# A change to a kernel

A Trainium2 kernel in raw Bass. Each change is traced through the code before it is run; then its result is given, and at the end why.

## The inputs

From the reference program:

~~~python
D_MODEL = 2048
BATCH = 1
SEQ = 512
DEPTH = 2
W_CONV = D_MODEL // 2
HEAD_DIM = 64
N_Q_HEADS = (D_MODEL // 2) // HEAD_DIM
N_KV_HEADS = N_Q_HEADS // 4
GQA_GROUP = N_Q_HEADS // N_KV_HEADS
W_ATT = N_Q_HEADS * HEAD_DIM
W_KV = N_KV_HEADS * HEAD_DIM
W_MIX = W_CONV + W_ATT
IN_SPLITS = [W_CONV, W_CONV, W_CONV, W_ATT, W_KV, W_KV, W_ATT]
W_IN = sum(IN_SPLITS)
CONV_WIDTH = 31
CONV_PAD = CONV_WIDTH // 2
WINDOW = 128
BLK = 128
NUM_BUCKETS = 32
MAX_DISTANCE = 128
PLE_DIM = 256
EPS = 1e-6
NEG = -1e30
DEPTH_2 = 1
N_MIXERS = 3
NORM_EPS = 1e-6
NEG_INF = -1e30
TINY = 1e-30
Q_BLOCK = 128
N_BUCKETS = 32
BUCKET_MAX_DIST = 2048
N_BIAS_HEADS = 16
LRU_WIDTH = D_MODEL
LRU_BLOCKS = 8
LRU_BLOCK_W = LRU_WIDTH // LRU_BLOCKS
CONV_W = 4
LRU_C = 8.0
DIL_PATTERNS = ((128, 1), (512, 4), (2048, 16))
N_DIL = len(DIL_PATTERNS)
DIL_HEADS = 16
DIL_HEAD_DIM = 64
DIL_WIDTH = DIL_HEADS * DIL_HEAD_DIM
DIL_IN_COLS = N_DIL * 3 * DIL_WIDTH + DIL_WIDTH
NSA_HEADS = 16
WIN = 512
def setup_inputs(seed=0):
    out = dict(first_inputs(seed))
    for name, value in second_inputs(seed + 1).items():
        if name != "x":
            out[name + "_2"] = value
    return out
def setup_inputs(seed=0):
    import zlib
    import numpy as np
    out = dict(_drawn_inputs(seed))
    spreads = {}
    factors = {'norm_g': 5.199,
     'conv_b': 3.633,
     'cln_g': 6.242,
     'cln_b': 6.936,
     'sink': 8.0,
     'pe_g': 15.867,
     'a_b_r_2': 40.429,
     'a_b_i_2': 8.0,
     'a_conv_b_2': 2.743}
    for name, (base, spread) in spreads.items():
        noise = np.random.default_rng([zlib.crc32(name.encode()), seed]).standard_normal(out[name].shape)
        drawn = base * np.exp(spread * noise) if base else spread * noise
        out[name] = jnp.asarray(drawn.astype(out[name].dtype))
    for name, factor in factors.items():
        out[name] = (out[name] * factor).astype(out[name].dtype)
    return out
~~~

## The kernel

This version passes the check below. Parts that the changes do not touch are left out, as marked.

~~~python
import concourse.bass as bass
from concourse import mybir
from contextlib import ExitStack, contextmanager
D = 2048
S = 512
P = 128
NT = D // P
DEPTH = 2
WC = D // 2
CT = WC // P
DH = 64
HQ, HKV, GQ = 16, 4, 4
TAPS = 31
MID = TAPS // 2
BLK = 128
NB = S // BLK
# ... lines 17 to 23 left out
RING = 4
A_U, KV_U, Z_U, OUT_U, PE_U, PG_U = 48, 8, 32, 32, 4, 32
A0 = 0
KV0 = A0 + A_U
Z0 = KV0 + KV_U
# ... lines 29 to 34 left out
B0 = DEPTH * LAYER_U
# ... lines 36 to 41 left out
N_KV, N_Z, N_OUT, N_PG, LAYER_N = 24, 28, 44, 60, 76
NB0 = DEPTH * LAYER_N
PAIRS = HQ // 2 * NB
# ... lines 45 to 48 left out
LV_W = V_CW + CT * TAPS
W_FG, W_PRE, W_POST, W_CB, W_BR, W_BI, W_LAM, W_CW = (16 * i for i in range(8))
W_NORM = W_CW + NT * TAPS2
V2_W = W_NORM + (DEPTH + 1) * NT
A_STEPS = TAPS + 4
LAYER_STEPS = CT * A_STEPS + 200
class Steps:
    def __init__(self, eng, sem):
        self.eng, self.sem, self.base, self.n = eng, sem, 0, 0
# ... lines 58 to 63 left out
    def loop(self, lo, hi, per):
        base, n = self.base, self.n
        with self.eng.Fori(lo, hi) as i:
            self.base, self.n = base + (i * per + (n - lo * per) if per else n), 0
            yield i
            assert self.n == per, (self.n, per)
        self.base, self.n = base, n + per * (hi - lo)
def pair_of(n):
    t, b = n // NB, n % NB
    lo, hi = max(0, b - 1), min(NB, b + 2)
    return t, b, t // GQ, lo, hi - lo
def build(nc, x, pin, lvec, vec2, relb, onehot, band, eye, w, out):
# ... lines 76 to 78 left out
    with ctx:
        def sb(name, cols, dt=F):
            return ctx.enter_context(nc.sbuf_tensor(name, [P, cols], dt))
        def sem(name):
            return ctx.enter_context(nc.semaphore(name))
        def tl(buf, t):
            return buf[:, bass.ds(t * S, S)]
        H = sb("H", NT * S)
        AR = 0
        PT = 2
        VT, KT, QT = 4, 6, 8
# ... lines 90 to 95 left out
        Y = sb("Y", NT * S)
        a2 = sb("a2", 6 * S)
        T = sb("T", 6 * S)
        acc = sb("acc", S)
        rs = sb("rs", S)
        ident = sb("ident", P)
        ones = sb("ones", P)
        lv = sb("lv", LV_W)
        v2 = sb("v2", V2_W)
        der = sb("der", 3 * NT)
        sm = sb("sm", 3 * 12)
        eps = sb("eps", 1)
        praw = a2[:, 0:PK * S]
        XCH0, XCL0, XCH1, XCL1 = (nc.alloc_sbuf_tensor_at(n, [P, 2 * S], R32, offset=nc.lookup_mloc(H).addr + (XC + 2 * i) * S * 4)
                                  for i, n in enumerate(("XCH0", "XCL0", "XCH1", "XCL1")))
        XCH, XCL = (XCH0, XCH1), (XCL0, XCL1)
        PH, PL = (nc.alloc_sbuf_tensor_at(n, [P, PK * S], R32, offset=nc.lookup_mloc(a2).addr + (1 + i) * PK * S * 4)
                  for i, n in enumerate(("PH", "PL")))
        banks = [ctx.enter_context(nc.psum_tensor(n, [P, S], F))
                 for n in ("acc0", "acc1", "att", "stat", "sc0", "sc1", "tr0", "tr1")]
# ... lines 116 to 125 stand in the diff
        line_dram = nc.dram_tensor("bias_line", [HQ, S], F)
        bias_dram = nc.dram_tensor("bias_band", [HQ, P, 3 * BLK], F).ap()
        raw_in = [sem(f"raw_in{s}") for s in range(RING)]
# ... lines 129 to 134 stand in the diff
        ident_in = sem("ident_in")
        relb_in = sem("relb_in")
        lv_in = sem("lv_in")
        line_out = sem("line_out")
        bias_in = sem("bias_in")
        p_in = sem("p_in")
        out_sent = sem("out_sent")
        tile_out = sem("tile_out")
        h_ready = sem("h_ready")
        hsq_ready = sem("hsq_ready")
        hsum_ready = sem("hsum_ready")
# ... lines 146 to 154 left out
        line_mm = sem("line_mm")
        line_ready = sem("line_ready")
# ... lines 157 to 204 left out
        def _(sp):
            def load(v, s):
                sp.dma_start(raw[:, s * UW:(s + 1) * UW],
                             w[bass.ds(v, 1)].rearrange("a p n -> (a p) n")).then_inc(raw_in[s], 16)
            def units(first, lo, hi, order=(0, 1, 2, 3)):
                with sp.Fori(0, (hi - lo) // RING) as i:
                    for s in range(RING):
                        sp.wait_ge(wl_ready, first + (i * RING + (lo + s + 1)))
                        load(first + (i * RING + (lo + order[s] + RING)), s)
            def pair_units(first, lo, hi):
# ... lines 215 to 264 stand in the diff
                    units(u0, Z0 + NB * (t - 1), Z0 + NB * t if t < CT - 1 else OUT0 - RING)
# ... lines 266 to 273 stand in the diff
                pair_units(u0, OUT0 + 8, PE0 - RING)
                units(u0, PE0 - RING, PG0 + 12)
                for c in range(4):
                    sp.wait_ge(h_ready, ly * NT + 4 * (c + 1))
                    h_dma(c, True)
                    if c < 2:
                        units(u0, PG0 + 12 + 8 * c, PG0 + 20 + 8 * c)
                    elif c == 2:
                        pair_units(u0, LAYER_U - RING, LAYER_U)
# ... lines 283 to 289 stand in the diff
                load(RG0 + n // GROUP_U * GROUP_U + gate_order(n // GROUP_U)[n % GROUP_U], n % RING)
            pair_units(B0, WO0 - RING - B0, WO0 - B0)
# ... lines 292 to 298 stand in the diff
            pair_units(B0, WP0 - B0, WG0 - B0)
            units(B0, WG0 - B0, UNITS - B0 - RING)
            for lo, hi in ((0, 4), (4, 8), (8, 12), (12, 14), (14, 15), (15, 16)):
                sp.wait_ge(o_ready, hi)
                sp.dma_start(out[:, lo * S:hi * S], H[:, lo * S:hi * S]).then_inc(out_sent, 16)
            sp.wait_ge(out_sent, 6 * 16)
        @block.gpsimd
        def _(pool):
            def lows(lo, hi):
                with pool.Fori(lo // RING, hi // RING) as i:
                    for s in range(RING):
                        pool.wait_ge(wh_ready, i * RING + (s + 1))
                        c = slice(s * UW, (s + 1) * UW)
# ... lines 312 to 315 left out
        def _(act):
            def high(s):
                c = slice(s * UW, (s + 1) * UW)
                act.activation(WH[:, c], raw[:, c], ACT.Copy).then_inc(wh_ready, 1)
            def prep(first, v):
                act.wait_ge(raw_in[v % RING], first * (16 // RING) + 16 * (v // RING + 2))
                act.wait_ge(w_used, first + (v + 1))
                high(v % RING)
            def prep_loop(first, lo, n, i, per):
                act.wait_ge(raw_in[n % RING], first * (16 // RING) + (i * (16 * per // RING) + 16 * ((lo + n) // RING + 2)))
                act.wait_ge(w_used, first + (i * per + (lo + n + 1)))
                high(n % RING)
            def preps(first, lo, hi):
                with act.Fori(0, (hi - lo) // RING) as i:
                    for s in range(RING):
                        prep_loop(first, lo, s, i, RING)
            def xhigh(t, src, scale=1.0):
                act.activation(tl(XH, t), src, ACT.Copy, scale=scale).then_inc(xh_ready, 1)
            def root(dst, count, mean):
                act.wait_ge(stat_done, count)
# ... lines 336 to 348 stand in the diff
                    act.wait_ge(raw_in[2 + t], 16)
                    high(2 + t)
                if t >= 3:
                    act.wait_ge(hsum_ready, t - 2)
                act.activation(tl(T, 3 + t % 3), tl(H, t), ACT.Square).then_inc(hsq_ready, 1)
            act.wait_ge(norm_ready, 1)
            for ly in range(DEPTH):
                u0 = ly * LAYER_U
                n0 = ly * LAYER_N
                root(rs[:, :], ly * 4 + 1, 1.0 / D)
                with act.Fori(0, CT // 2) as i:
                    for h in range(2):
                        for k in range(6):
                            prep_loop(u0, A0, 6 * h + k, i, 12)
                            if k == 2:
                                act.wait_ge(tile_out, n0 + (i * 6 + (3 * h + 1 + 2)))
# ... lines 365 to 369 left out
                for t in range(CT):
# ... lines 371 to 373 left out
                    act.activation(tl(T, t % 2), tl(Y, t), ACT.Square).then_inc(ysq_ready, 1)
# ... lines 375 to 379 left out
                for j in range(2):
                    act.wait_ge(vtr_done, ly * 2 + (j + 1))
                    act.activation(H[:, VT * S:(VT + 2) * S].rearrange("p (t c) -> p t c", t=NB)[:, :, j * P:(j + 1) * P],
                                   TR[j][:, :].rearrange("p (t c) -> p t c", t=NB), ACT.Copy).then_inc(v_ready, 1)
                def exps(n):
                    st = sm[:, 12 * (n % 3):12 * (n % 3) + 12]
# ... lines 386 to 391 left out
                def probs_out(n):
# ... lines 393 to 396 left out
                    for hh in range(2):
                        act.wait_ge(tr_done, ly * (2 * PAIRS) + (2 * n + hh + 1))
                        act.activation(pt[:, 0:nk, hh, :], TR[hh][:, 0:nk * BLK].rearrange("p (k q) -> p k q", k=nk),
                                       ACT.Copy).then_inc(pt_ready, 1)
                for n, u in enumerate(UNIT_AT):
                    if u is not None:
                        if u == Z_U - 1:
                            act.wait_ge(w_used, u0 + OUT0)
                            for t in range(2):
                                xhigh(t, tl(Y, t))
                        else:
                            prep(u0, Z0 + u)
                        if u % 2 == 1:
                            j = u // 2
                            act.wait_ge(tile_out, n0 + (N_Z + j + 1 + 2))
# ... lines 412 to 416 left out
                    if u is not None and u % 2 == 0 and u // 2 < CT:
                        act.wait_ge(ln_ready, ly * CT + (u // 2 + 1))
                        act.activation(tl(T, 5), tl(Y, u // 2), ACT.Tanh).then_inc(ln_th, 1)
                prep(u0, OUT0 - 1)
                for t in range(2, NT):
                    act.wait_ge(y_ready, ly * NT + (t + 1))
                    xhigh(t, tl(Y, t))
                preps(u0, OUT0, OUT0 + 16)
                act.wait_ge(p_in, ly * 16 + 16)
                act.activation(PH[:, :], praw, ACT.Copy).then_inc(ph_ready, 1)
                preps(u0, OUT0 + 16, PE0)
                for t in range(NT):
# ... lines 429 to 432 left out
                    act.activation(tl(Y, t), FOUR[t % 4][:, :], ACT.Copy, scale=0.5).then_inc(e_out, 1)
                    if t == 0:
                        act.wait_ge(tile_out, n0 + (N_PG + 2))
                    xhigh(t, tl(H, t))
                act.wait_ge(e_out, ly * NT + NT)
                for t in range(NT):
# ... lines 439 to 442 left out
                    act.activation(tl(T, 2 + t % 2), tl(Y, t), ACT.Square).then_inc(esq_ready, 1)
                prep(u0, PG0 + 2)
                prep(u0, PG0 + 3)
                root(rs[:, :], ly * 4 + 4, 4.0 / D)
                def gate(t):
                    act.wait_ge(tile_out, n0 + (N_PG + t + 1 + 2))
                    act.activation(tl(T, t % 2), tl(T, t % 2), ACT.Tanh).then_inc(g_th, 1)
                def square(t):
                    act.wait_ge(h_ready, ly * NT + (t + 1))
                    act.wait_ge(hsum_ready, ly * NT + (NT + t - 1))
                    act.activation(tl(T, 2 + t % 2), tl(H, t), ACT.Square).then_inc(hsq_ready, 1)
                    if ly == DEPTH - 1:
# ... lines 455 to 478 left out
            def xc_high(g):
                for m in range(2):
                    act.wait_ge(xc_ready, 2 * g + m + 1)
                    act.activation(tl(XCH[g % 2], m), tl(Y, 2 * g + m), ACT.Copy).then_inc(xch_ready, 1)
            prep(B0, 0)
            act.wait_ge(fsum_ready, NT)
            root(tl(T, 5), DEPTH * 4 + 1, 1.0 / D)
            prep(B0, 1)
            act.wait_ge(fvar_ready, 1)
            act.activation(rs[:, :], tl(T, 4), ACT.Sqrt, bias=eps[:, 0:1], scale=1.0 / D).then_inc(root_ready, 1)
            prep(B0, 2)
            prep(B0, 3)
            preps(B0, 4, 16)
# ... lines 492 to 498 stand in the diff
            for g in range(GROUPS):
                k = RG0 - B0 + GROUP_U * g
                def gate_tanh(m):
                    act.wait_ge(tile_out, NB0 + 16 + 2 * g + m + 1 + 2)
                    act.activation(tl(T, 2 + m), tl(T, m), ACT.Tanh).then_inc(gt_th, 1)
                if g == 0:
# ... lines 505 to 532 left out
                if g == GROUPS - 1:
                    for t in range(UT):
                        xhigh(t, tl(Y, t))
                gate_tanh(1)
                prep(B0, k + 4)
            for t in range(UT, NT):
                act.wait_ge(y2_ready, t + 1)
                xhigh(t, tl(Y, t))
            def osquares(lo, hi):
                with act.Fori(lo, hi) as i:
                    for j in range(2):
# ... lines 544 to 546 left out
                        act.activation(tl(T, j), G[j][:, :], ACT.Square).then_inc(osq_ready, 1)
            for k in range(3):
                prep(B0, WO0 - B0 + k)
            for j in range(2):
# ... lines 551 to 553 left out
                act.activation(tl(T, j), SC[j][:, :], ACT.Square).then_inc(osq_ready, 1)
            osquares(1, 4)
            act.wait_ge(p_in, DEPTH * 16 + 16)
            act.activation(PH[:, :], praw, ACT.Copy).then_inc(ph_ready, 1)
            osquares(4, 8)
            def e_evict(t):
                if t % 4 == 3:
                    prep(B0, WP0 - B0 + t // 4)
                else:
                    act.wait_ge(e_done, DEPTH * 12 + (t // 4 * 3 + t % 4 + 1))
                if t == 4:
                    act.wait_ge(pl_ready, DEPTH + 1)
                if t >= 6:
                    act.wait_ge(h2_ready, t - 5)
                act.activation(e_tile(t), E_BANKS[t % 4][:, :], ACT.Copy, scale=0.5).then_inc(e_out, 1)
            def h2_high(t):
                act.wait_ge(h2_ready, t + 1)
                if t % 2 == 0:
                    xhigh(t, TR[t // 2 % 2][:, :])
                    act.activation(tl(H, t), TR[t // 2 % 2][:, :], ACT.Copy).then_inc(h_copied, 1)
# ... lines 574 to 576 left out
            root(N[:, :], DEPTH * 4 + 3, 1.0 / D)
# ... lines 578 to 584 left out
            def wgate(first, j, i=0):
                act.wait_ge(tile_out, i * 2 + (NB0 + 48 + first + j + 1 + 2))
# ... lines 587 to 600 left out
        def _(dve):
            chain = Steps(dve, dve_chain)
            did, settle = chain.did, chain.settle
            def col(v, c):
                return v[:, bass.ds(c, 1)]
            def stt(out_, in0, scalar, in1, op0, op1):
                return dve.scalar_tensor_tensor(out_, in0, scalar, in1, op0, op1)
            def xlow(t, src, count, scale=1.0):
                dve.wait_ge(xh_ready, count)
                stt(tl(XL, t), src, scale, tl(XH, t).bitcast(F), ALU.mult, ALU.subtract).then_inc(xl_ready, 1)
            def inv_rms(dst, count):
# ... lines 612 to 617 stand in the diff
            pre2 = v2[:, W_NORM + DEPTH * NT:W_NORM + (DEPTH + 1) * NT]
            dve.tensor_tensor(pre2, pre2, v2[:, W_PRE:W_PRE + NT], ALU.mult).then_inc(norm_ready, 1)
# ... lines 620 to 630 stand in the diff
                    dve.wait_ge(hsum_ready, t - 1)
                add = dve.tensor_tensor(part[:, :], part[:, :], tl(T, 3 + t % 3), ALU.add)
                if t < NT - 1:
                    add.then_inc(hsum_ready, 1)
                else:
                    did(add)
            settle()
            dve.wait_ge(hsum_ready, NT - 1)
            dve.tensor_tensor(acc[:, :], acc[:, :], rs[:, :], ALU.add).then_inc(hsum_ready, 1)
            dve.wait_ge(norm_ready, 1)
            for ly in range(DEPTH):
                u0 = ly * LAYER_U
                n0 = ly * LAYER_N
                x0 = ly * (3 * NT)
                def taken(n):
                    dve.wait_ge(w_used, u0 + n)
                inv_rms(rs[:, :], ly * 3 + 1)
                settle()
                did(dve.memset(VB[:, :], 0.0))
                with chain.loop(0, CT // 2, 2 * A_STEPS) as i:
                    for h in range(2):
                        t = i * 2 + h
                        u = i * 12 + 6 * h
                        n = i * 6 + 3 * h
# ... lines 655 to 663 stand in the diff
                        settle()
                        dve.wait_ge(lv_in, ly * 16 + 16)
                        wcol = lambda j: col(lv, t * TAPS + (V_CW + j))
                        did(dve.tensor_scalar(y, a[:, :], wcol(MID), col(lv, t + V_CB), ALU.mult, ALU.add))
                        c2 = tl(T, 3)
                        did(dve.tensor_scalar(c2[:, 1:S], a[:, 0:S - 1], wcol(MID - 1), None, ALU.mult))
                        did(dve.memset(c2[:, 0:1], 0.0))
                        side = [j for j in range(TAPS) if j not in (MID, MID - 1)]
                        for k, j in enumerate(side):
                            lo, hi = max(0, MID - j), min(S, S + MID - j)
                            dst = y if k % 2 == 0 else c2
                            settle(1)
                            did(stt(dst[:, lo:hi], a[:, lo + j - MID:hi + j - MID], wcol(j), dst[:, lo:hi],
# ... lines 677 to 685 stand in the diff
                        settle()
                        did(dve.tensor_tensor(VB[:, :], VB[:, :], y, ALU.add))
                settle()
                dve.tensor_copy(acc[:, :], VB[:, :]).then_inc(ysum_ready, 1)
                for j in range(2):
                    taken(KV0 + 2 * j + 2)
                    dve.tensor_tensor(tl(H, KT + j), G[j][:, :], rs[:, :], ALU.mult).then_inc(tile_out, 1)
# ... lines 693 to 696 left out
                for t in range(CT):
                    dve.tensor_tensor(tl(Y, t), tl(Y, t), tl(T, 4), ALU.subtract).then_inc(yc_ready, 1)
# ... lines 699 to 705 left out
                def values(j):
                    taken(KV0 + 4 + 2 * j + 2)
                    dve.tensor_tensor(tl(H, PT + j), G[j][:, :], rs[:, :], ALU.mult).then_inc(tile_out, 1)
# ... lines 709 to 711 left out
                def ln(t):
                    settle()
                    did(stt(tl(Y, t), tl(Y, t), lv[:, V_LG + t:V_LG + t + 1], tl(T, 4), ALU.mult, ALU.mult))
                    settle()
                    dve.tensor_scalar(tl(Y, t), tl(Y, t), lv[:, V_LB + t:V_LB + t + 1], 0.5, ALU.add,
                                      ALU.mult).then_inc(ln_ready, 1)
                def swish(t):
                    dve.wait_ge(ln_th, ly * CT + (t + 1))
                    did(stt(tl(Y, t), tl(T, 5), 1.0, tl(Y, t), ALU.add, ALU.mult))
                def stats(n):
                    return sm[:, 12 * (n % 3):12 * (n % 3) + 12]
                def scores(n):
                    t, b, _, lo, nk = pair_of(n)
# ... lines 725 to 729 left out
                    did(dve.tensor_copy(st[:, 4:6], lv[:, h0:h0 + 2]))
                    for hh in range(2):
                        off = 3 * S + (t % 2 * 2 + hh) * 3 * BLK + (BLK if b == 0 else 0)
                        dve.tensor_tensor_reduce(pbuf(n)[:, hh * 3 * BLK:hh * 3 * BLK + nk * BLK],
                                                 SC[hh][:, 0:nk * BLK], a2[:, off:off + nk * BLK], 1.0,
                                                 lv[:, h0 + hh:h0 + hh + 1],
# ... lines 736 to 751 left out
                def att_out(n):
                    t, b, _, _, _ = pair_of(n)
                    dve.wait_ge(pv_done, ly * PAIRS + (n + 1))
                    dve.tensor_copy(tl(H, QT + t)[:, b * BLK:(b + 1) * BLK], VB[:, 0:BLK]).then_inc(att_ready, 1)
                def silu(j):
                    dve.wait_ge(z_th, ly * NT + (j + 1))
                    did(stt(tl(T, j % 2), tl(T, 2 + j % 2), 1.0, tl(T, j % 2), ALU.add, ALU.mult))
                    if j >= CT:
                        dve.wait_ge(att_ready, ly * PAIRS + NB * (j - CT + 1))
                    settle()
                    dve.tensor_tensor(tl(Y, j), tl(Y, j) if j < CT else tl(H, QT + j - CT), tl(T, j % 2),
                                      ALU.mult).then_inc(y_ready, 1)
                for n, u in enumerate(UNIT_AT):
# ... lines 765 to 773 left out
                    if u is not None and u % 2 == 1:
# ... lines 775 to 777 left out
                        taken(Z0 + 2 * j + 2)
                        stt(tl(T, j % 2), G[j % 2][:, :], 0.5, rs[:, :], ALU.mult, ALU.mult).then_inc(tile_out, 1)
                    if 3 <= n < PAIRS + 3:
                        att_out(n - 3)
                for t in range(NT):
                    if t == 2:
                        silu(NT - 1)
                    xlow(t, tl(Y, t), x0 + (NT + t + 1))
# ... lines 786 to 792 stand in the diff
                    for j in range(4):
                        add_out(i, j)
                dve.wait_ge(ph_ready, ly + 1)
                dve.tensor_tensor(PL[:, :], praw, PH[:, :].bitcast(F), ALU.subtract).then_inc(pl_ready, 1)
                with chain.loop(2, 4, 0) as i:
                    for j in range(4):
                        add_out(i, j)
                dve.wait_ge(tile_out, n0 + (N_PG + 2))
                for t in range(NT):
                    xlow(t, tl(H, t), x0 + (2 * NT + t + 1))
                for t in range(NT):
                    dve.wait_ge(esq_ready, ly * NT + (t + 1))
                    if t == 0:
                        dve.tensor_copy(VB[:, :], tl(T, 2)).then_inc(esum_ready, 1)
                    else:
                        dve.wait_ge(esum_ready, ly * NT + t)
                        dst = VB if t < NT - 1 else acc
                        dve.tensor_tensor(dst[:, :], VB[:, :], tl(T, 2 + t % 2), ALU.add).then_inc(esum_ready, 1)
# ... lines 811 to 814 left out
                def scaled(t):
                    if t:
                        dve.wait_ge(h_ready, ly * NT + t)
                    did(stt(es[:, :], tl(Y, t), lv[:, V_PEG + t:V_PEG + t + 1], ers[:, :], ALU.mult, ALU.mult))
                def gated(t):
                    dve.wait_ge(g_th, ly * NT + (t + 1))
                    settle()
                    did(stt(es[:, :], tl(T, t % 2), 1.0, es[:, :], ALU.add, ALU.mult))
                    settle()
                    dve.tensor_tensor(tl(H, t), tl(H, t), es[:, :], ALU.add).then_inc(h_ready, 1)
                def sums(t):
                    dve.wait_ge(hsq_ready, ly * NT + (NT + t + 1))
                    if t == 0:
                        dve.tensor_copy(VB[:, :], tl(T, 2)).then_inc(hsum_ready, 1)
                    else:
                        dve.wait_ge(hsum_ready, ly * NT + (NT + t))
                        dst = VB if t < NT - 1 else acc
                        dve.tensor_tensor(dst[:, :], VB[:, :], tl(T, 2 + t % 2), ALU.add).then_inc(hsum_ready, 1)
                    if ly == DEPTH - 1:
# ... lines 834 to 840 left out
                def next_low(t):
                    xlow(t, tl(H, t), x0 + (3 * NT + t + 1), col(v2, ly * NT + (W_NORM + NT + t)))
# ... lines 843 to 845 left out
                did(dve.reciprocal(ers[:, :], rs[:, :]))
# ... lines 847 to 873 left out
            xb = DEPTH * 3 * NT
            rs1 = tl(T, 5)
            inv_rms(rs1, DEPTH * 3 + 1)
            settle()
            dve.wait_ge(stat_done, DEPTH * 4 + 2)
# ... lines 879 to 885 left out
            def conv_loop(lo, hi):
                with chain.loop(lo, hi, 4 * (TAPS2 - 1)) as i:
                    for j in range(4):
                        t = i * 4 + j
                        dve.wait_ge(w_used, i * 8 + (XB0 + (2 * j + 2 if j else 3)))
                        dve.tensor_tensor(tl(T, j % 2), QUAD[j][:, :], rs[:, :], ALU.mult).then_inc(tile_out, 1)
# ... lines 892 to 904 left out
            def xc_low(g):
                for m in range(2):
                    dve.wait_ge(xch_ready, 2 * g + m + 1)
                    dve.tensor_tensor(tl(XCL[g % 2], m), tl(Y, 2 * g + m), tl(XCH[g % 2], m).bitcast(F),
# ... lines 909 to 934 left out
            did(stt(p_, p_, 2.0, s_, ALU.mult, ALU.mult))
# ... lines 936 to 943 left out
            for g in range(GROUPS):
                y = lambda m: tl(Y, 2 * g + m)
                u = RG0 + GROUP_U * g
                def halved(m):
                    dve.wait_ge(w_used, u + (3 if m == 0 else 5))
                    stt(tl(T, m), G[m][:, :], 0.5, rs[:, :], ALU.mult, ALU.mult).then_inc(tile_out, 1)
                def silu(m):
                    dve.wait_ge(gt_th, 2 * g + m + 1)
                    did(stt(tl(T, 2 + m), tl(T, 2 + m), 1.0, tl(T, m), ALU.add, ALU.mult))
# ... lines 953 to 960 left out
                for m in range(2):
                    stt(y(m), ti(m), 1.0, y(m), ALU.add, ALU.mult).then_inc(la_ready, 1)
                halved(0)
                dve.wait_ge(lru_exp, 6 * g + 6)
                for m in range(2):
                    stt(la(m), ti(m), 1.0, la(m), ALU.add, ALU.mult).then_inc(var_ready, 1)
# ... lines 967 to 969 left out
                for m in range(2):
                    did(stt(y(m), la(m), 0.5, y(m), ALU.mult, ALU.mult))
# ... lines 972 to 976 left out
                if g == GROUPS - 1:
                    for t in range(6):
                        xlow(t, tl(Y, t), xb + NT + t + 1)
                halved(1)
                if g == GROUPS - 1:
                    for t in range(6, UT):
                        xlow(t, tl(Y, t), xb + NT + t + 1)
                silu(1)
                settle()
                gate_scan(1)
            for t in range(UT, NT):
# ... lines 988 to 994 stand in the diff
                    dve.tensor_copy(VB[:, :], tl(T, j)).then_inc(osum_ready, 1)
                else:
                    dst = acc if last else VB
                    dve.tensor_tensor(dst[:, :], VB[:, :], tl(T, j), ALU.add).then_inc(osum_ready, 1)
                dve.tensor_scalar(tl(Y, t), bank[:, :], col(v2, t + W_POST), None, ALU.mult).then_inc(tile_out, 1)
                dve.wait_ge(osum_ready, t + 1)
            def oloop(lo, hi):
                with chain.loop(lo, hi, 2) as i:
                    for j in range(2):
                        otile(i * 2 + j, j, G[j])
            for j in range(2):
                otile(j, j, SC[j], first=j == 0, wait_all=False)
            oloop(1, 4)
            dve.wait_ge(ph_ready, DEPTH + 1)
            dve.tensor_tensor(PL[:, :], praw, PH[:, :].bitcast(F), ALU.subtract).then_inc(pl_ready, 1)
            oloop(4, 7)
            otile(NT - 2, 0, G[0])
            otile(NT - 1, 1, G[1], last=True)
            dve.wait_ge(root_ready, DEPTH * 3 + 3)
# ... lines 1014 to 1018 left out
            for t in range(NT):
                if t:
                    dve.wait_ge(h2_ready, t)
                did(dve.tensor_tensor(VB[:, :], tl(H, t), N[:, :], ALU.mult))
# ... lines 1023 to 1029 left out
                dve.tensor_tensor(dst, VB[:, :], tl(Y, t), ALU.add).then_inc(h2_ready, 1)
# ... lines 1031 to 1034 left out
            did(dve.tensor_copy(rs[:, :], N[:, :]))
            dve.wait_ge(h2_ready, NT)
            dve.wait_ge(xl_ready, xb + 3 * NT)
            dve.wait_ge(e_out, DEPTH * NT + NT)
            settle()
            def wtile(t, j, bank, used, e):
                did(dve.tensor_tensor(tl(H, t), tl(H, t), N[:, :], ALU.mult))
                dve.wait_ge(w_used, used)
                stt(tl(T, j), bank[:, :], 0.5, rs[:, :], ALU.mult, ALU.mult).then_inc(tile_out, 1)
                dve.wait_ge(wg_th, t + 1)
                did(stt(tl(T, j), tl(T, j), 1.0, e, ALU.add, ALU.mult))
                settle()
                dve.tensor_tensor(tl(H, t), tl(H, t), tl(T, j), ALU.add).then_inc(o_ready, 1)
            for t in range(6):
                wtile(t, t % 2, SC[t] if t < 2 else G[t % 2], WG0 + (3 + t if t < 2 else 2 * t + 2), e_tile(t))
            with chain.loop(3, NT // 2, 4) as i:
                for j in range(2):
                    wtile(i * 2 + j, j, G[j], i * 4 + (WG0 + 2 * j + 2), tl(Y, i * 2 + (j - 6)))
        @block.tensor
        def _(pe):
            def three(bank, s, wt, xh, xl, first, last):
                c = slice(s * UW + wt * P, s * UW + (wt + 1) * P)
                pe.matmul(bank, WH[:, c], xh, start=first, stop=False)
                pe.matmul(bank, WH[:, c], xl, start=False, stop=False)
                return pe.matmul(bank, WL[:, c], xh, start=False, stop=last)
            def unit(u, s, half, bank, x_first=None):
                pe.wait_ge(wl_ready, u + 1)
                for k in range(UT):
                    kt = half * UT + k
                    if x_first is not None:
                        pe.wait_ge(xl_ready, x_first + (kt + 1))
                    last = three(bank[:, :], s, k, tl(XH, kt), tl(XL, kt), kt == 0, kt == NT - 1)
                last.then_inc(w_used, 1)
            def pair_unit(u, s, half, two, x_first):
                pe.wait_ge(wl_ready, u + 2)
                for k in range(UT):
                    kt = half * UT + k
                    first, final = kt == 0, kt == NT - 1
                    if x_first is not None:
                        pe.wait_ge(xl_ready, x_first + (kt + 1))
                    cols = [slice((s + b) * UW + k * P, (s + b) * UW + (k + 1) * P) for b in range(2)]
                    for b in range(2):
                        pe.matmul(two[b][:, :], WH[:, cols[b]], tl(XH, kt), start=first, stop=False)
# ... lines 1078 to 1083 left out
            def tile(n, u, s, bank, x_first=None):
                pe.wait_ge(tile_out, n + 1)
                unit(u, s, 0, bank, x_first)
                unit(u + 1, s + 1, 1, bank, x_first)
            def two_tiles(n, u, x_first):
                tile(n, u, 0, G[0], x_first)
                tile(n + 1, u + 2, 2, G[1])
            def tiles(n, u, x_first, count, lo=0):
                with pe.Fori(lo, count // 2) as i:
                    two_tiles(n + i * 2, u + i * 4, x_first)
            def quad_tile(n, u, j, x_first=None):
                pe.wait_ge(tile_out, n + (j - 1))
                unit(u + 2 * j, 2 * j % RING, 0, QUAD[j], x_first)
                unit(u + (2 * j + 1), (2 * j + 1) % RING, 1, QUAD[j], x_first)
            def quads(n, u, lo, hi=NT // 4):
                with pe.Fori(lo, hi) as i:
                    for j in range(4):
# ... lines 1101 to 1109 stand in the diff
                    if c == 0:
                        pe.wait_ge(wl_ready, first + (j + 1))
                    if t >= 4:
                        pe.wait_ge(e_out, n * NT + (t - 3))
                    elif sums is not None and t >= 2:
                        pe.wait_ge(tile_out, NB0 + 48 + t - 1)
                    for k in range(PK):
                        last = three(to[c][:, :], j, PK * c + k, tl(PH, k), tl(PL, k), k == 0, k == PK - 1)
                    last.then_inc(e_done if c < 3 else w_used, 1)
                    if t == 1 and sums is not None:
                        pe.wait_ge(osum_ready, sums)
                        stat()
            for ly in range(DEPTH):
# ... lines 1123 to 1147 stand in the diff
                    unit(u, 2 * k % RING, 0, G[k % 2])
                    if k == 3:
                        pe.wait_ge(vsum_ready, ly * CT + CT)
                        stat()
                    unit(u + 1, (2 * k + 1) % RING, 1, G[k % 2])
                    if k == 1:
                        pe.wait_ge(ysum_ready, ly + 1)
                        stat()
                pe.wait_ge(tile_out, n0 + (N_Z + 2))
                for j in range(2):
                    for t in range(NB):
                        c = slice(t * P, (t + 1) * P)
                        last = pe.transpose(TR[j][:, c], tl(H, PT + j)[:, c], ident[:, :])
                    last.then_inc(vtr_done, 1)
                def scores(n):
                    t, b, kt, lo, nk = pair_of(n)
                    if n:
                        pe.wait_ge(scores_taken, ly * (2 * PAIRS) + 2 * n)
                    for hh in range(2):
                        r = slice(hh * DH, (hh + 1) * DH)
                        pe.matmul(SC[hh][:, 0:nk * BLK], tl(H, QT + t)[r, b * BLK:(b + 1) * BLK],
                                  tl(H, KT + kt)[r, lo * BLK:(lo + nk) * BLK],
                                  start=True, stop=True).then_inc(scores_done, 1)
                def turn(n):
# ... lines 1172 to 1177 left out
                    for hh in range(2):
                        for k in range(nk):
                            c = slice(k * BLK, (k + 1) * BLK)
                            last = pe.transpose(TR[hh][:, c], pbuf(n)[:, (3 * hh + k) * BLK:(3 * hh + k + 1) * BLK], ident[:, :])
                        last.then_inc(tr_done, 1)
                def values(n):
                    _, _, kt, lo, nk = pair_of(n)
# ... lines 1185 to 1187 left out
                    for k in range(nk):
                        for hh in range(2):
                            v0 = VT * S + (lo + k) * 2 * P + (2 * kt + hh) * DH
                            last = pe.matmul(VB[hh * DH:(hh + 1) * DH, 0:BLK], H[:, v0:v0 + DH],
# ... lines 1192 to 1194 left out
                for n, u in enumerate(UNIT_AT):
                    for kt in range(Z_CUTS[n], Z_CUTS[n + 1]):
                        v, k = kt // UT, kt % UT
                        if kt % NT == 0:
                            pe.wait_ge(tile_out, n0 + (N_Z + kt // NT + 1))
                        if k == 0:
                            pe.wait_ge(wl_ready, u0 + (Z0 + v + 1))
                        last = three(G[kt // NT % 2][:, :], v % RING, k, tl(XH, kt % NT), tl(XL, kt % NT),
# ... lines 1203 to 1211 left out
                with pe.Fori(0, NT // 4) as i:
                    for h in range(2):
                        pe.wait_ge(tile_out, n0 + (i * 4 + (N_OUT + 2 * h)))
                        pair_unit(u0 + (i * 8 + (OUT0 + 4 * h)), 0, 0, OUT_BANKS[2 * h:2 * h + 2], x0 + NT if h == 0 else None)
                        pair_unit(u0 + (i * 8 + (OUT0 + 4 * h + 2)), 2, 1, OUT_BANKS[2 * h:2 * h + 2], x0 + NT if h == 0 else None)
                pe.wait_ge(tile_out, n0 + (N_OUT + 16))
                pe.wait_ge(pl_ready, ly + 1)
                embed(u0 + PE0, ly, None)
                pe.wait_ge(tile_out, n0 + (N_PG + 2))
                quad_tile(n0 + N_PG, u0 + PG0, 0, x0 + 2 * NT)
                quad_tile(n0 + N_PG, u0 + PG0, 1)
                pe.wait_ge(esum_ready, ly * NT + NT)
                stat()
                for j in (2, 3):
                    pe.wait_ge(e_out, ly * NT + (NT - 4 + j - 1))
                    quad_tile(n0 + N_PG, u0 + PG0, j)
                quads(n0 + N_PG, u0 + PG0, 1)
            xb = DEPTH * 3 * NT
# ... lines 1230 to 1232 left out
            pe.wait_ge(hsum_ready, DEPTH * NT + NT)
            stat()
            pe.wait_ge(fsum_ready, NT)
            pe.matmul(VB[:, :], ones[:, :], tl(T, 4), start=True, stop=True).then_inc(stat_done, 1)
# ... lines 1237 to 1274 left out
            pe.wait_ge(pl_ready, DEPTH + 1)
            embed(WP0, DEPTH, NT, E_BANKS)
            pe.wait_ge(e_out, DEPTH * NT + NT - 2)
            pair_unit(WG0, 0, 0, SC, xb + 2 * NT)
            pair_unit(WG0 + 2, 2, 1, SC, xb + 2 * NT)
            for j in range(2):
                pe.wait_ge(e_out, DEPTH * NT + NT - 1 + j)
# ... lines 1282 to 1291 left out
    both = np.stack([r, i], 1)
# ... lines 1293 to 1319 left out
def kernel(**inputs):
# ... lines 1321 to 1325 left out
    for l in range(DEPTH):
        wi = a["w_in"][l]
        val, glu, az, q, k, v, bz = np.split(wi, np.cumsum([WC, WC, WC, WC, HKV * DH, HKV * DH]), axis=1)
# ... lines 1329 to 1367 left out
~~~

## The check

Each version is built for the chip and then run in the instruction-level simulator with its race detector on. The run must end, and the outputs must be finite and agree with the reference within bounds. A version can fail by a data race, a semaphore race, a deadlock, NaN or inf, wrong values, a read of memory that it has not written, or a refusal by the build. The simulator fills memory that was never written with NaN and refuses most reads of bytes that still belong to an earlier tile.

## Change 1, to the kernel above

~~~diff
--- before.py
+++ after.py
@@ -116,10 +116,12 @@
         G, VB, N, SC, TR = banks[0:2], banks[2], banks[3], banks[4:6], banks[6:8]
         FOUR = banks[4:8]
         OUT_BANKS = (FOUR[0], FOUR[1], G[0], G[1])
+        TRIO = (G[0], G[1], SC[0])
         QUAD = (G[0], G[1], SC[0], SC[1])
         E_BANKS = (SC[0], SC[1], G[0], G[1])
         def e_tile(t):
             return tl(T, 2 + t) if t < 4 else tl(a2, t - 4) if t < 6 else tl(Y, t - 6)
+        X_PARTS = ((0, 2), (2, 4), (4, 8), (8, 12), (12, 16))
         def pbuf(n):
             return H[:, AR * S:AR * S + 6 * BLK] if n % 3 == 2 else a2[:, n % 3 * 6 * BLK:(n % 3 + 1) * 6 * BLK]
         h_spill = nc.dram_tensor("h_spill", [P, NT * S], F).ap()
@@ -129,6 +131,8 @@
         wh_ready = sem("wh_ready")
         wl_ready = sem("wl_ready")
         w_used = sem("w_used")
+        x_in = [sem(f"x_in{c}") for c in range(5)]
+        warm = sem("warm")
         h_in = [sem(f"h_in{c}") for c in range(4)]
         h_out = [sem(f"h_out{c}") for c in range(4)]
         vec2_in = sem("vec2_in")
@@ -215,50 +219,51 @@
                 units(first, lo, hi, (0, 2, 1, 3))
             def gate_order(g):
                 return (0, 1, 2, 3, 4) if g == 0 else (1, 0, 2, 3, 4)
-            def h_dma(c, store):
+            def h_dma(c, store, first=False):
                 part = slice(c * 4 * S, (c + 1) * 4 * S)
                 if store:
                     sp.dma_start(h_spill[:, part], H[:, part]).then_inc(h_out[c], 16)
                 else:
-                    sp.dma_start(H[:, part], h_spill[:, part]).then_inc(h_in[c], 16)
+                    sp.dma_start(H[:, part], x[:, part] if first else h_spill[:, part]).then_inc(h_in[c], 16)
             def load_bias(t):
                 c = 3 * S + t % 2 * 6 * BLK
                 sp.dma_start(a2[:, c:c + 6 * BLK].rearrange("p (g k) -> p g k", g=2),
                              bias_dram[2 * t:2 * t + 2].rearrange("g q k -> q g k")).then_inc(bias_in, 16)
             def load_x(c):
-                sp.dma_start(H[:, c * 4 * S:(c + 1) * 4 * S], x[:, c * 4 * S:(c + 1) * 4 * S]).then_inc(h_in[c], 16)
+                part = slice(X_PARTS[c][0] * S, X_PARTS[c][1] * S)
+                sp.dma_start(H[:, part], x[:, part]).then_inc(x_in[c], 16)
             load(0, 0)
+            load_x(0)
             sp.dma_start(v2[:, :], vec2).then_inc(vec2_in, 16)
-            load_x(0)
+            load_x(1)
+            load_x(2)
+            load(1, 1)
+            load_x(3)
+            load_x(4)
+            load(2, 2)
+            load(3, 3)
             sp.dma_start(ones[0:32, 0:HQ], relb).then_inc(relb_in, 16)
             sp.dma_start(T[0:32, 0:S], onehot).then_inc(relb_in, 16)
             sp.dma_start(T[0:HQ, S:2 * S], band).then_inc(relb_in, 16)
+            sp.dma_start(lv[:, :], lvec[0]).then_inc(lv_in, 16)
             sp.dma_start(ident[:, :], eye).then_inc(ident_in, 16)
-            load_x(1)
-            load(1, 1)
-            load_x(2)
-            load_x(3)
-            load(2, 2)
-            load(3, 3)
-            sp.wait_ge(line_ready, 1)
-            sp.dma_start(line_dram.ap(), T[0:HQ, 2 * S:3 * S]).then_inc(line_out, 16)
             for s in range(RING):
                 sp.wait_ge(wl_ready, s + 1)
                 load(RING + s, s)
-                if s < 2:
-                    for c in (2 * s, 2 * s + 1):
-                        sp.wait_ge(h_in[c], 16)
-                        h_dma(c, True)
+            sp.wait_ge(line_ready, 1)
+            sp.dma_start(line_dram.ap(), T[0:HQ, 2 * S:3 * S]).then_inc(line_out, 16)
             sp.wait_ge(line_out, 16)
             sp.dma_start(bias_dram, bass.AP(line_dram, P - 1, [[S, HQ], [-1, P], [1, 3 * BLK]])).then_inc(line_out, 16)
             for ly in range(DEPTH):
                 u0 = ly * LAYER_U
                 sp.wait_ge(hsum_ready, ly * NT + NT)
-                sp.dma_start(lv[:, :], lvec[bass.ds(ly, 1)].rearrange("a p n -> (a p) n")).then_inc(lv_in, 16)
+                if ly:
+                    sp.dma_start(lv[:, :], lvec[ly]).then_inc(lv_in, 16)
+                units(u0, 4, 12)
                 sp.wait_ge(line_out, 32)
                 load_bias(0)
                 load_bias(1)
-                units(u0, 4, Z0 + NB)
+                units(u0, 12, Z0 + NB)
                 for t in range(2, CT):
                     sp.wait_ge(scores_taken, ly * (2 * PAIRS) + 2 * NB * (t - 1))
                     load_bias(t)
@@ -266,8 +271,9 @@
                 pair_units(u0, OUT0 - RING, OUT0)
                 sp.wait_ge(y_ready, ly * NT + NT)
                 for c in range(4):
-                    sp.wait_ge(h_out[c], ly * 16 + 16)
-                    h_dma(c, False)
+                    if ly:
+                        sp.wait_ge(h_out[c], ly * 16)
+                    h_dma(c, False, ly == 0)
                 pair_units(u0, OUT0, OUT0 + 8)
                 sp.wait_ge(tr_done, ly * (2 * PAIRS) + 2 * PAIRS)
                 sp.dma_start(praw, pin[bass.ds(ly, 1)].rearrange("a p n -> (a p) n")).then_inc(p_in, 16)
@@ -283,7 +289,7 @@
                         units(u0, LAYER_U, LAYER_U + RING)
             units(B0, 4, RG0 - RING - B0)
             for c in range(2):
-                sp.wait_ge(h_out[c], DEPTH * 16 + 16)
+                sp.wait_ge(h_out[c], DEPTH * 16)
                 h_dma(c, False)
             for n in range(GROUPS * GROUP_U):
                 sp.wait_ge(wl_ready, RG0 - RING + n + 1)
@@ -292,7 +298,7 @@
             units(B0, WO0 - B0, WO0 - B0 + 2 * RING)
             sp.wait_ge(y2_ready, NT)
             for c in range(2, 4):
-                sp.wait_ge(h_out[c], DEPTH * 16 + 16)
+                sp.wait_ge(h_out[c], DEPTH * 16)
                 h_dma(c, False)
             sp.dma_start(praw, pin[DEPTH]).then_inc(p_in, 16)
             units(B0, WO0 - B0 + 2 * RING, WP0 - B0)
@@ -336,13 +342,18 @@
                 act.activation(dst, N[:, :], ACT.Sqrt, bias=eps[:, 0:1], scale=mean).then_inc(root_ready, 1)
             def norm_col(n, t):
                 return v2[:, bass.ds(n * NT + (W_NORM + t), 1)]
+            act.wait_ge(tile_out, 1)
+            act.activation(sm[:, 0:1], eps[:, 0:1], ACT.Copy).then_inc(warm, 1)
+            act.wait_ge(raw_in[0], 16)
+            high(0)
             act.wait_ge(vec2_in, 16)
             for t in range(NT):
-                if t % 8 == 0:
-                    act.wait_ge(raw_in[t // 8], 16)
-                    high(t // 8)
-                if t % 4 == 0:
-                    act.wait_ge(h_in[t // 4], 16)
+                if t == 6:
+                    act.wait_ge(raw_in[1], 16)
+                    high(1)
+                for c, (lo, hi) in enumerate(X_PARTS):
+                    if t == lo:
+                        act.wait_ge(x_in[c], 16)
                 xhigh(t, tl(H, t), v2[:, W_NORM + t:W_NORM + t + 1])
             for t in range(NT):
                 if t < 2:
@@ -492,7 +503,7 @@
             act.wait_ge(lam_ready, 1)
             act.activation(T[:, 4 * S:4 * S + NT], T[:, 4 * S:4 * S + NT], ACT.Exp, scale=-1.0).then_inc(lam_exp, 1)
             for c in range(4):
-                act.wait_ge(h_out[c], DEPTH * 16 + 16)
+                act.wait_ge(h_out[c], DEPTH * 16)
             xc_high(0)
             preps(B0, 16, RG0 - B0)
             la, ti, dk = (lambda m: tl(a2, m)), (lambda m: tl(a2, 2 + m)), (lambda m: tl(a2, 4 + m))
@@ -612,6 +623,7 @@
                 dve.wait_ge(root_ready, count)
                 did(dve.reciprocal(dst, dst))
             dve.memset(eps[:, :], EPS).then_inc(tile_out, 1)
+            dve.memset(tl(Y, 0), 0.0).then_inc(warm, 1)
             did(dve.memset(rs[:, :], 0.0))
             dve.memset(acc[:, :], 0.0).then_inc(tile_out, 1)
             dve.wait_ge(vec2_in, 16)
@@ -620,11 +632,11 @@
             dve.wait_ge(tile_out, 2)
             for t in range(NT):
                 xlow(t, tl(H, t), t + 1, v2[:, W_NORM + t:W_NORM + t + 1])
-                if t == 3:
+            for t in range(NT):
+                if t == 8:
                     dve.wait_ge(line_mm, 1)
                     dve.tensor_tensor(T[0:HQ, 2 * S:3 * S], SC[0][0:HQ, :], T[0:HQ, S:2 * S], ALU.add).then_inc(line_ready, 1)
                     dve.memset(ones[:, :], 1.0).then_inc(ones_ready, 1)
-            for t in range(NT):
                 part = acc if t % 2 == 0 else rs
                 dve.wait_ge(hsq_ready, t + 1)
                 if t >= 2:
@@ -655,9 +667,9 @@
                         a, val = TR[h], SC[1]
                         y = tl(Y, t)
                         taken(u + 3)
-                        stt(tl(T, h), G[h % 2][:, :], 0.5, rs[:, :], ALU.mult, ALU.mult).then_inc(tile_out, 1)
+                        stt(tl(T, h), TRIO[0][:, :], 0.5, rs[:, :], ALU.mult, ALU.mult).then_inc(tile_out, 1)
                         taken(u + 4)
-                        stt(val[:, :], G[(h + 1) % 2][:, :], 0.5, rs[:, :], ALU.mult, ALU.mult).then_inc(tile_out, 1)
+                        stt(val[:, :], TRIO[1][:, :], 0.5, rs[:, :], ALU.mult, ALU.mult).then_inc(tile_out, 1)
                         dve.wait_ge(glu_th, ly * CT + (t + 1))
                         dve.wait_ge(tile_out, n0 + (n + 2 + 2))
                         did(stt(a[:, :], tl(T, h), 1.0, val[:, :], ALU.add, ALU.mult))
@@ -677,9 +689,9 @@
                                     ALU.mult, ALU.add))
                             if k == 18:
                                 taken(u + 6)
-                                for c in range(4):
-                                    dve.wait_ge(h_out[c], ly * 16 + 16)
-                                stt(tl(H, t + QT), G[h % 2][:, :], DH ** -0.5, rs[:, :],
+                                for c in range(4 if ly else 0):
+                                    dve.wait_ge(h_out[c], ly * 16)
+                                stt(tl(H, t + QT), TRIO[2][:, :], DH ** -0.5, rs[:, :],
                                     ALU.mult, ALU.mult).then_inc(tile_out, 1)
                         settle()
                         did(dve.tensor_tensor(y, y, c2, ALU.add))
@@ -786,7 +798,7 @@
                 def add_out(i, j):
                     t = i * 4 + j
                     for c in range(4):
-                        dve.wait_ge(h_in[c], ly * 16 + 32)
+                        dve.wait_ge(h_in[c], ly * 16 + 16)
                     taken(i * 8 + (OUT0 + j // 2 * 4 + 3 + j % 2))
                     dve.tensor_tensor(tl(H, t), tl(H, t), OUT_BANKS[j][:, :], ALU.add).then_inc(tile_out, 1)
                 with chain.loop(0, 2, 0) as i:
@@ -988,7 +1000,7 @@
                 xlow(t, tl(Y, t), xb + NT + t + 1)
             def otile(t, j, bank, first=False, last=False, wait_all=True):
                 for c in range(4) if wait_all else (0,):
-                    dve.wait_ge(h_in[c], DEPTH * 16 + 32)
+                    dve.wait_ge(h_in[c], DEPTH * 16 + 16)
                 did(stt(tl(H, t), tl(H, t), col(v2, t + W_FG), rs1, ALU.mult, ALU.mult))
                 dve.wait_ge(osq_ready, t + 1)
                 if first:
@@ -1101,9 +1113,9 @@
                         quad_tile(n + i * 4, u + i * 8, j)
             def stat():
                 pe.matmul(N[:, :], ones[:, :], acc[:, :], start=True, stop=True).then_inc(stat_done, 1)
-            pe.wait_ge(relb_in, 48)
-            pe.matmul(SC[0][0:HQ, :], ones[0:32, 0:HQ], T[0:32, 0:S], start=True, stop=True).then_inc(line_mm, 1)
-            pe.wait_ge(ident_in, 16)
+            pe.wait_ge(warm, 2)
+            for _ in range(3):
+                pe.matmul(VB[:, :], tl(Y, 0)[:, 0:P], tl(Y, 0), start=True, stop=True)
             def embed(first, n, sums, to=FOUR):
                 for t in range(NT):
                     j, c = t // 4, t % 4
@@ -1123,25 +1135,30 @@
                 u0 = ly * LAYER_U
                 n0 = ly * LAYER_N
                 x0 = ly * (3 * NT)
+                def a_tile(n, u, k, x_first=None, first=NT):
+                    if ly or first >= 3:
+                        pe.wait_ge(tile_out, n)
+                    unit(u, 2 * k % RING, 0, TRIO[k % 3], x_first)
+                    unit(u + 1, (2 * k + 1) % RING, 1, TRIO[k % 3], x_first)
                 if ly == 0:
-                    tile(n0, u0, 0, G[0], x0)
-                    pe.wait_ge(tile_out, n0 + 2)
-                    unit(u0 + 2, 2, 0, G[1])
+                    a_tile(n0, u0, 0, x0, 0)
+                    pe.wait_ge(relb_in, 48)
+                    pe.matmul(SC[0][0:HQ, :], ones[0:32, 0:HQ], T[0:32, 0:S], start=True, stop=True).then_inc(line_mm, 1)
+                    a_tile(n0 + 1, u0 + 2, 1, None, 1)
+                    pe.wait_ge(ident_in, 16)
+                    pe.wait_ge(line_ready, 1)
                     pe.wait_ge(ones_ready, 1)
-                    pe.wait_ge(hsum_ready, NT)
-                    stat()
-                    unit(u0 + 3, 3, 1, G[1])
                 else:
                     pe.wait_ge(tile_out, n0)
                     pair_unit(u0, 0, 0, G, x0)
-                    pe.wait_ge(hsum_ready, ly * NT + NT)
-                    stat()
                     pair_unit(u0 + 2, 2, 1, G, x0)
+                pe.wait_ge(hsum_ready, ly * NT + NT)
+                stat()
                 for k in range(2, 6):
-                    tile(n0 + k, u0 + 2 * k, 2 * k % RING, G[k % 2])
+                    a_tile(n0 + k, u0 + 2 * k, k, None, k)
                 with pe.Fori(1, CT // 2) as i:
                     for k in range(6):
-                        tile(n0 + (i * 6 + k), u0 + (i * 12 + 2 * k), 2 * k % RING, G[k % 2])
+                        a_tile(n0 + (i * 6 + k), u0 + (i * 12 + 2 * k), k)
                 for k in range(4):
                     u = u0 + (KV0 + 2 * k)
                     pe.wait_ge(tile_out, n0 + (N_KV + k + 1))
~~~

### Trace

1. The hunks, in order.
 - Setup: `TRIO` (G0, G1, SC0), `X_PARTS`, semaphores `x_in[0..4]` and `warm`.
 - SP: x loads in five parts on `x_in`, startup loads reordered, `lv` for layer 0 loaded early, startup store of H to `h_spill` removed, layer 0 reloads H from `x`, `h_out` thresholds down by 16, `units(4, Z0+NB)` split at 12.
 - ACT: a warm copy into `sm[:, 0:1]`, `high(0)` and `high(1)` moved, `x_in` waits, a lower `h_out` wait.
 - DVE: memset of Y tile 0, line addition moved to t == 8 of the sum loop, evictions from `TRIO`, `h_in`/`h_out` thresholds.
 - PE: three warm matmuls into VB, `a_tile` over three banks, line matmul after tile 0, `stat` moved.

2. Does a `TRIO` tile overwrite an unevicted bank? `tile_out` starts at 2 from the two memsets, so after tiles 0..m are evicted it is m+3. Tile n reuses tile n-3's bank and needs n. `a_tile` waits `tile_out, n`: tile 3 waits 3 (tile 0 out), tile 6 waits 6 (tile 3 out), tile 23 waits 23 (tile 20 out). Tiles 0, 1, 2 of layer 0 skip the wait and have fresh banks, apart from SC0's line use. The count is exact.

3. Does DVE read the matching bank? With n = 6i + 3h, n mod 3 is 0, so the three evictions are `TRIO[0]`, `[1]`, `[2]`. Those are units u..u+5, and `taken(u+3)`, `taken(u+4)`, `taken(u+6)` come after the needed units. For `taken(u+3)` PE must begin tile n+1, which waits for n+1 while DVE has already given n+2. No cycle arises there.

4. Who else holds SC0? In the A loop DVE uses `TR[h]` and `SC[1]`. In layer 0 the line matmul writes SC0, DVE reads it and increments `line_ready`; PE waits `line_ready, 1` before tile 2. In layer 1 tile 2 waits n0+2, meaning every one of layer 0's 76 tiles, QUAD in SC0 included, is evicted. Afterwards KV tile 0 writes G0 and waits n0+25, when tiles 0..22 are out; its old occupant is tile 21. KV tile 1 waits 26, all 24 out. Scores follow `N_Z + 2` = 30, all 28 out. No bank overlap is found.

5. Can startup deadlock? SP's first loads need no wait. ACT runs `high(0)`, then tiles 0..5, `high(1)`, the rest, then `high(2)`, `high(3)` in the square loop, so `wh_ready` still counts slots 0, 1, 2, 3 as Pool expects. PE tile 0 needs `wl_ready` 2 and `xl_ready` 16; DVE's sixteen `xlow` calls depend only on ACT. DVE at t == 8 waits `line_mm`, which PE issues after tile 0 and `relb_in` 48. PE tile 1 needs units 2 and 3, which ACT gives at squares 0 and 1. Then `hsum_ready` 16, `stat`, root, and only then unit 4's preparation for tile 2. SP loads units 4..7 after `wl_ready` 1..4, ahead of the `line_ready` wait. The order closes.

6. Are units skipped by the split? `units(u0, 4, 12)` loads 8..15 in two trips; `units(u0, 12, 60)` loads 16..63 in twelve. Startup gave 4..7. Nothing is lost. Bias loads merely move later, before the remaining units, and `line_out` 32 depends on no later unit.

7. Does moving `stat` in layer 1 block? The second `pair_unit` needs `wl_ready` u0+4. ACT's preparation in a layer's loop begins with unit u0+4 after `root`, so u0..u0+3 are prepared before it; SP loads them through `pair_units(u0, LAYER_U - RING, LAYER_U)`. PE can finish both before `stat`.

8. Are the H counters consistent? `h_in`: 16 in layer 0, 32 in layer 1, 48 at the end. `add_out` waits ly*16+16 and `otile` waits 48. `h_out`: 16 after layer 0's end store, 32 after layer 1's. Layer 1's reload and query write wait 16; the final reloads and ACT wait 32. The data restored in layer 0 is x itself, equal to the former spill. In layer 0 no store reads H, so the dropped wait before the query write protects nothing. H's startup readers finish before `stat`, root and the first query eviction.

9. New startup accesses. DVE writes all of Y tile 0 and increments `warm`; ACT copies `eps` after `tile_out` 1, whose first increment is the eps memset itself. PE waits 2, the sum of both, so no other increments can meet it. The warm operands are fp32 [128,128] and [128,512] into one bank, legal for TensorE. Their result in VB is never read. Later DVE `memset(VB)` comes after `inv_rms`, hence after root, hence after `stat_done`; the Trainium skill's tensor page states that matmuls complete in program order, so VB writes and Y reads are over. The same chain orders ACT's `sm` write before the attention statistics.

10. Moved constants. `ones` holds relb until the line matmul; DVE waits `line_mm` before filling it with 1.0 and PE waits `ones_ready` before `stat`. `relb_in` 48 counts all three DMAs, so the band that DVE reads has landed too. T tile 2's line is read by SP's DMA; the printed A code writes T tiles 0, 1 and 3, and units from 16 on wait on SP past `line_out` 32. `lv` layer 0 is waited with `lv_in` 16, layer 1 with 32; `lvec[ly]` is a [P, n] view as `pin[DEPTH]` is. Lines 365 to 369 and 90 to 95 are not printed; nothing shown conflicts with them.

11. x parts. `X_PARTS` covers tiles 0..15 without gap; ACT waits each `x_in` at t = 0, 2, 4, 8, 12, and DVE reads H only after `xh_ready`. Each semaphore has one DMA, so 16 means landed.

12. Weighing: no fault follows from the printed lines. The riskiest new access is tile 2 into SC0, closed in layer 0 by `pe.wait_ge(line_ready, 1)` and in layer 1 by the `tile_out` wait of n0+2. The forecast is that the version passes, with some doubt left to omitted lines.

Verdict before the run: it passes the check (chance of passing: 86 in 100).

### Result

The version passed the check. It also gave the right result on a Trainium2 chip.

## Why change 1 passed

A near version failed with a data race:

~~~text
PsumBankConflict: PSUM bank conflict (core 0): PE WRITE(acc0) and the earlier DVE READ(acc0) both use PSUM bank 0, partitions 0-31, and nothing orders them: the earlier instruction is DVE instruction #81 and engine PE is only synchronized with DVE instructions through #68.
[cut]
~~~

From that version to this one:

~~~diff
--- before.py
+++ after.py
@@ -1136,14 +1136,14 @@
                 n0 = ly * LAYER_N
                 x0 = ly * (3 * NT)
-                def a_tile(n, u, k, x_first=None):
-                    if k >= 3 or n0:
+                def a_tile(n, u, k, x_first=None, first=NT):
+                    if ly or first >= 3:
                         pe.wait_ge(tile_out, n)
                     unit(u, 2 * k % RING, 0, TRIO[k % 3], x_first)
                     unit(u + 1, (2 * k + 1) % RING, 1, TRIO[k % 3], x_first)
                 if ly == 0:
-                    a_tile(n0, u0, 0, x0)
+                    a_tile(n0, u0, 0, x0, 0)
                     pe.wait_ge(relb_in, 48)
                     pe.matmul(SC[0][0:HQ, :], ones[0:32, 0:HQ], T[0:32, 0:S], start=True, stop=True).then_inc(line_mm, 1)
-                    a_tile(n0 + 1, u0 + 2, 1)
+                    a_tile(n0 + 1, u0 + 2, 1, None, 1)
                     pe.wait_ge(ident_in, 16)
                     pe.wait_ge(line_ready, 1)
@@ -1156,5 +1156,5 @@
                 stat()
                 for k in range(2, 6):
-                    a_tile(n0 + k, u0 + 2 * k, k)
+                    a_tile(n0 + k, u0 + 2 * k, k, None, k)
                 with pe.Fori(1, CT // 2) as i:
                     for k in range(6):
~~~

Three banks rotate through `TRIO[k % 3]`, so A tile n overwrites the bank of tile n-3. The rule, from the code, is that DVE must have evicted tile n-3 first. `tile_out` starts at 2 from the two memsets and reads m+3 once tiles 0..m are out. Hence `pe.wait_ge(tile_out, n)` is exactly the needed count: tile 6 waits 6, which means tile 3 is out.

The near version skipped that wait with `if k >= 3 or n0`. Its loop calls pass k = 0..5, so in layer 0, where `n0` is 0, tiles 6, 7 and 8 (and the first three of each later trip) had no wait. The last one before tile 6 is tile 5's, for 5: tile 2 out.

The message names the bank, acc0, and DVE #81 against #68. The pair is likely tile 6's write against tile 3's eviction. If only compute instructions count, the numbers fit: after tile 2's eviction at `k == 18` come ten more `stt`, two adds, then tile 3's eviction, 13 later.

The new `if ly or first >= 3`, with `first=NT` as the default, makes every loop call wait. Only tiles 0, 1 and 2 of layer 0 skip it, and their banks hold no earlier tile.

The trace in hindsight. The forecast was right. Step 2 decided it: its counts of 3, 6 and 23 recount correctly and close the very hole that the near version left open, though step 12 ranked tile 2's use of SC0 as riskier.

Step 8 is false in "In layer 0 no store reads H": `h_dma(c, True)` runs at the end of layer 0 too. The true fact is that no store reads H before layer 0's query write.

Step 7's claim that `u0..u0+3` are prepared before `root` rests partly on left-out ACT lines, and step 10 named omitted lines. The passing run shows that neither hid a fault.

To carry over. When bank reuse is guarded by a condition that skips the first tiles, evaluate it with the arguments the loop passes: an index that restarts each trip, with a layer base of 0, can skip the wait on later tiles too.
